# A change to a kernel

A Trainium2 kernel in Tile. Each change is traced through the code before it is run; then its result is given, and at the end why.

## The inputs

From the reference program:

~~~python
D_MODEL = 1024
BATCH = 1
SEQ = 512
DEPTH = 1
NSA_HEADS = 8
NSA_KV_GROUPS = 2
NSA_HEAD_DIM = 64
NSA_WIDTH = NSA_HEADS * NSA_HEAD_DIM
NSA_KV_WIDTH = NSA_KV_GROUPS * NSA_HEAD_DIM
CMP_LEN = 32
CMP_STRIDE = 16
CMP_HIDDEN = 256
SEL_BLOCK = 64
SEL_TOPN = 16
WINDOW = 512
Q_BLOCK = 128
ROPE_THETA = 500000.0
ROPE_DIM = NSA_HEAD_DIM // 4
RET_HEADS = 4
RET_QK_DIM = 128
RET_V_DIM = 256
RET_QK_WIDTH = RET_HEADS * RET_QK_DIM
RET_V_WIDTH = RET_HEADS * RET_V_DIM
RET_CHUNK = 128
RET_ROPE_BASE = 10000.0
RMS_EPS = 1e-6
GN_EPS = 1e-6
PROJ_SIZES = (
    NSA_WIDTH,
    NSA_KV_WIDTH,
    NSA_KV_WIDTH,
    NSA_KV_WIDTH,
    NSA_KV_WIDTH,
    NSA_KV_WIDTH,
    NSA_KV_WIDTH,
    NSA_HEADS * 3,
    NSA_WIDTH,
    RET_QK_WIDTH,
    RET_QK_WIDTH,
    RET_V_WIDTH,
    RET_V_WIDTH,
    D_MODEL,
    D_MODEL,
)
PROJ_TOTAL = sum(PROJ_SIZES)
kernel_name = "hybrid_nsa_retention_gated_block"
_drawn_inputs = setup_inputs
def setup_inputs(seed: int = 0) -> dict:
    key = jax.random.key(seed)
    ks = jax.random.split(key, 16)
    f32 = jnp.float32
    nrm = lambda k, shape, fan_in: jax.random.normal(k, shape, f32) * (fan_in ** -0.5)
    cmp_in = CMP_LEN * NSA_HEAD_DIM
    return {
        "x": jax.random.normal(ks[0], (BATCH, SEQ, D_MODEL), f32),
        "norm_pre": 1.0 + 0.05 * jax.random.normal(ks[1], (D_MODEL,), f32),
        "w_in": nrm(ks[2], (D_MODEL, PROJ_TOTAL), D_MODEL),
        "b_nsa_gate": 0.1 * jax.random.normal(ks[3], (NSA_HEADS * 3,), f32),
        "cmp_pe_k": 0.02 * jax.random.normal(ks[4], (CMP_LEN, NSA_HEAD_DIM), f32),
        "cmp_w1_k": nrm(ks[5], (cmp_in, CMP_HIDDEN), cmp_in),
        "cmp_w2_k": nrm(ks[6], (CMP_HIDDEN, NSA_HEAD_DIM), CMP_HIDDEN),
        "cmp_pe_v": 0.02 * jax.random.normal(ks[7], (CMP_LEN, NSA_HEAD_DIM), f32),
        "cmp_w1_v": nrm(ks[8], (cmp_in, CMP_HIDDEN), cmp_in),
        "cmp_w2_v": nrm(ks[9], (CMP_HIDDEN, NSA_HEAD_DIM), CMP_HIDDEN),
        "w_nsa_o": nrm(ks[10], (NSA_WIDTH, D_MODEL), NSA_WIDTH),
        "w_ret_o": nrm(ks[11], (RET_V_WIDTH, D_MODEL), RET_V_WIDTH),
        "w_out": nrm(ks[12], (D_MODEL, D_MODEL), D_MODEL),
        "norm_post": 1.0 + 0.05 * jax.random.normal(ks[13], (D_MODEL,), f32),
    }
def setup_inputs(seed=0):
    import zlib
    import numpy as np
    out = dict(_drawn_inputs(seed))
    spreads = {}
    factors = {'b_nsa_gate': 8.0, 'cmp_pe_k': 64.0, 'cmp_pe_v': 8.0}
    for name, (base, spread) in spreads.items():
        noise = np.random.default_rng([zlib.crc32(name.encode()), seed]).standard_normal(out[name].shape)
        drawn = base * np.exp(spread * noise) if base else spread * noise
        out[name] = __import__('jax').numpy.asarray(drawn.astype(out[name].dtype))
    for name, factor in factors.items():
        out[name] = (out[name] * factor).astype(out[name].dtype)
    return out
~~~

## The kernel

This version passes the check below. Parts that the changes do not touch are left out, as marked.

~~~python
from contextlib import ExitStack
import numpy as np
import concourse.bass as bass
import concourse.tile as tile
from concourse import mybir
from concourse._compat import with_exitstack
from concourse.masks import make_identity
FT = mybir.dt.float32
FR = mybir.dt.float32r
BF = mybir.dt.bfloat16
AF = mybir.ActivationFunctionType
OP = mybir.AluOpType
AX = mybir.AxisListType
PSUM = bass.MemoryType.PSUM
P = 128
SEQ, D = 512, 1024
NT = SEQ // P
KD = D // P
NEG = -3.0e38
GH = [1.0 - 2.0 ** (-5.0 - h) for h in range(4)]
C_Q, C_A, C_C, C_Z = 0, 512, 1024, 1304
C_QR, C_KR, C_VR, C_ZR, C_MA, C_MB = 1816, 2328, 2840, 3864, 4888, 5912
NR, NW = 4, 9
PLAN = (("Z", 0), ("MA", 0), ("ZR", 0), ("QK", 0), ("VR", 0), ("PAIR", 1), ("VR", 1),
        ("MB", 0), ("NO", 0), ("RO", 0), ("MA", 1), ("NO", 1), ("MB", 1), ("RO", 1))
SEVEN = (("MA", 1), ("MB", 1))
MAIN = 9
LAG, PE_LAG = 55.0, 60.0
TAIL = {"act": 110.0, "dve": 82.0, "pool": 45.0}
MARGIN = 50.0
MARGINS = {"tail_m": 250.0, "tail_qk": 250.0, "att_cmp": 0.0, "att_head": 100.0, "tail_q": 0.0, "tail_zr": 0.0, "split_lo": 100.0, "zr_end": 150.0, "tail_z": 400.0, "splitter": 250.0, "qk_end": 250.0, "ret": 20.0, "x_split": 400.0}
SOON = 2
PSOON = 3
ISSUE = 8.0
SLACK = 700.0
WAKE = 7
SIGN, SIGN_LAG = 4, 22000.0
HOLD_C = 1200.0
EARLY = 1300.0
HOLD = 800.0
OSUMS = (1, 0, 0, 0, 1, 0, 0, 0)
FIRST, NEXT, BESIDE = 6, 19, 4000.0
DVE_BIAS = 500
class Order:
    def __init__(self):
        self.now = 0.0
        self.eng = {"act": 0.0, "dve": 0.0, "pool": 0.0, "dma": 0.0}
        self.ring = 500.0
        self.flying = [0.0] * 8
        self.moving = 0.0
        self.port = 0.0
        self.after = 0.0
        self.cos, self.n = [], 0
        self.flags = set()
    def spawn(self, gen, prio):
        self.cos.append([prio, self.n, 0.0, gen])
        self.n += 1
    def need(self, *names):
        return lambda: all(n in self.flags for n in names)
    def pe(self, cost, r=0.0, after=0.0):
        cost += 0.0 if after else self.after
        self.after = after
        self.now = max(self.now, r + LAG) + cost
        return self.now + 170.0
    def begin(self, e, r=0.0, port=False):
        return max(self.eng[e], r + LAG, self.port if port else 0.0)
    def op(self, e, cost, r=0.0, port=False):
        self.eng[e] = self.begin(e, r, port) + cost + ISSUE
        if port:
            self.port = self.eng[e]
        return self.eng[e] + TAIL[e]
    def dma(self, nbytes, r=0.0, n=1):
        for _ in range(n):
            self.ring = max(self.ring, r + LAG, self.flying.pop(0) + LAG) + 475
            self.beside = self.ring < self.moving
            self.eng["dma"] = max(self.eng["dma"], self.ring + 625) + nbytes / n / (190.0 if self.beside else 380.0)
            self.flying.append(self.eng["dma"] + 910 + BESIDE * self.beside)
        return self.flying[-1]
    def sums(self, e, ns):
        self.moving = max(self.moving, e) + ns
    def run(self):
        while self.cos:
            best = None
            for c in sorted(self.cos, key=lambda c: (c[0]() if callable(c[0]) else c[0], c[1])):
                w, e = c[2] if isinstance(c[2], tuple) else (c[2], None)
                if callable(w):
                    if not w():
                        continue
                    w = 0.0
# ... lines 90 to 92 left out
                if w <= self.now:
                    best = c
                    break
                if best is None or w < best_w:
                    best, best_w = c, w
            assert best is not None, f"nothing can be issued {[c[3].__name__ for c in self.cos]} {sorted(self.flags)}"
            if isinstance(best[2], tuple):
                self.now = max(self.now, best[2][0] + LAG, self.eng[best[2][1]] - SLACK)
            elif not callable(best[2]):
                self.now = max(self.now, best[2] + LAG)
            try:
                best[2] = next(best[3])
                if best[2] is None:
                    best[2] = 0.0
            except StopIteration:
                self.cos.remove(best)
class Ring:
    def __init__(self, items, lag=0.0):
        self.free, self.lag = [(0.0, x) for x in items], lag
    def get(self):
        while not self.free:
            yield lambda: bool(self.free)
        r, x = self.free.pop(0)
        yield r + self.lag
        return x
    def put(self, x, r=0.0):
        self.free.append((r, x))
@with_exitstack
def block_kernel(ctx: ExitStack, tc, x, xT, x0s, ws, small, w2s, norm_post, rope_r, dmask, out):
    nc = tc.nc
    V, S, G, T, DMA = nc.vector, nc.scalar, nc.gpsimd, nc.tensor, nc.sync
    sp = ctx.enter_context(tc.tile_pool(name="small", bufs=1))
    cp = ctx.enter_context(tc.tile_pool(name="const", bufs=1))
    wp = ctx.enter_context(tc.tile_pool(name="wts", bufs=1))
    hp_ = ctx.enter_context(tc.tile_pool(name="hT", bufs=1))
    bp = ctx.enter_context(tc.tile_pool(name="big", bufs=1))
    rp = ctx.enter_context(tc.tile_pool(name="raw", bufs=1))
    dp = ctx.enter_context(tc.tile_pool(name="sums", bufs=1, space=bass.MemoryType.DRAM))
    ep = ctx.enter_context(tc.tile_pool(name="end", bufs=1))
    pp = ctx.enter_context(tc.tile_pool(name="ps", bufs=1, space=PSUM))
    ctx.enter_context(tc.manual_schedule())
    arena_l = bp.tile([P, 28 * 256], FT, name="arena_l", tag="low")
    arena_f = bp.tile([P, 14 * 256], FT, name="arena_f")
    arena_r = bp.tile([P, 70 * 256], FR, name="arena_r")
    def at(kb, n, dt=FT):
        o = int(kb * 256)
        if dt == FR:
            return arena_r[:, o:o + n]
        assert o >= 28 * 256 or o + n <= 28 * 256
        return arena_f[:, o - 28 * 256:o - 28 * 256 + n] if o >= 28 * 256 else arena_l[:, o:o + n]
    def f(ap):
        return ap.bitcast(FT)
    banks = [pp.tile([P, 512], FT, name=f"bank{i}") for i in range(8)]
    ACC, PS, PT, PO = (Ring(b, PE_LAG) for b in (banks[0:2], banks[2:4], banks[4:6], banks[6:8]))
    od = Order()
    def size(a):
        n = 1
        for k in a.shape[1:]:
            n *= k
        return n
    def far(a):
        return a.space == PSUM
    def near(*aps):
        return not any(far(a) for a in aps)
    def part(a, ns):
        return ns if far(a) and a.shape[0] < P else 0
    def act_ns(o, i, k=0):
        return 0.833 * size(o) + (51 + part(i, 110) if far(i) else 93) + 93 * k
    def copy_ns(o, i, k=0):
        return (1.042 if far(i) else 0.521) * size(o) + 69 + 61 * k + part(i, 93)
    def lazy(*vals):
        return sum(v is not None and not isinstance(v, (int, float)) for v in vals)
    def act(o, i, func=AF.Copy, r=0.0, **kw):
        S.activation(o, i, func, **kw)
        return od.op("act", act_ns(o, i, lazy(kw.get("bias"), kw.get("scale"))) + (95 if "accum_out" in kw else 0), r)
    def cp_any(o, i, r=0.0):
        cd = copy_ns(o, i)
        if od.begin("act", r) + act_ns(o, i) <= od.begin("dve", r, near(i)) + cd + DVE_BIAS:
            return act(o, i, r=r)
        V.tensor_copy(o, i)
        return od.op("dve", cd, r, near(i))
    def tt(o, a, b, op, r=0.0, e="dve"):
        (V if e == "dve" else G).tensor_tensor(o, a, b, op=op)
        if op == OP.pow:
            return od.op(e, 300 + 164 * size(o), r, True)
        return od.op(e, (1.042 * size(o) + 69 + max(part(a, 93), part(b, 93))) if e == "dve" else (2.36 * size(o) + 77), r, e == "pool" or near(o, a, b))
    def ts(o, a, s1, s2, op0, op1=None, r=0.0):
        if op1 is None:
            V.tensor_scalar(o, a, s1, None, op0=op0)
        else:
            V.tensor_scalar(o, a, s1, s2, op0=op0, op1=op1)
        return od.op("dve", copy_ns(o, a, lazy(s1, s2)), r, near(o, a))
    def stt(o, a, s, b, op0, op1, r=0.0):
        V.scalar_tensor_tensor(o, a, s, b, op0=op0, op1=op1)
        return od.op("dve", 1.042 * size(o) + 69 + 61 * lazy(s) + max(part(a, 93), part(b, 93)), r, near(o, a, b))
    def recip(o, a, r=0.0):
        V.reciprocal(o, a)
        return od.op("dve", 8.3 * size(o) + 66, r)
    def mm(ps, a, b, start, stop, r=0.0, cost=None):
        T.matmul(ps, a, b, start=start, stop=stop)
        return od.pe(cost or (0.4418 * size(b) + 2 if size(b) > 64 else 112 if a.shape[-1] > 64 else 54), r)
    def tr(ps, a, idn, r=0.0):
        T.transpose(ps, a, idn)
        return od.pe(86 if a.dtype == FR else 108, r, 45.0 if a.dtype == FR else 31.0)
    def mm3(ps, ah, al, bh, bl, first, last, r=0.0):
        mm(ps, ah, bh, first, False, r)
        mm(ps, ah, bl, False, False)
        return mm(ps, al, bh, False, last)
    def sub_split(lo, src, hi, r, e="dve"):
        return tt(lo, src, f(hi), OP.subtract, r, e)
    rsrow = bp.tile([P, SEQ], FT, name="rsrow")
    V.memset(rsrow[:, 0:P], 0.0)
    ident = cp.tile([P, P], FT, name="ident")
    make_identity(nc, ident)
    identr = cp.tile([P, P], FR, name="identr")
    V.tensor_copy(identr, ident)
    sg0 = bp.tile([P, 2048], FT, name="sg")
    identp = sg0[:, 512:640]
    V.tensor_copy(identp.rearrange("p (l c) -> p l c", l=16), ident.rearrange("p (c l) -> p l c", l=16))
    nhalf = cp.tile([P, 4], FT, name="nhalf")
    G.memset(nhalf, -0.5)
    hTh = hp_.tile([P, KD, SEQ], FR, name="hTh")
    hTl = hp_.tile([P, KD, SEQ], FR, name="hTl")
    qT = [at(4 * t, 1024, FR).rearrange("p (h c) -> p h c", h=8) for t in range(NT)]
    kA = at(16, 2048, FR).rearrange("p (b g c) -> p b g c", b=2, g=2)
    kB = at(24, 2048, FR).rearrange("p (b g c) -> p b g c", b=2, g=2)
    VS = at(32, 2048, FR).rearrange("p (t b g s c) -> p t b g s c", t=NT, b=2, g=2, s=2)
    Xs = [at(44 + 8 * i, 2048, FR).rearrange("p (l s c) -> p l s c", l=16, s=2) for i in range(2)]
    PHL = Ring([at(o, 1024, FR) for o in (60, 64, 40)])
    pcz = at(68, 512, FR)
    PC = Ring([pcz[0:96]])
# ... lines 224 to 228 left out
    VR = [Ring([(at(o, 512, FR), at(o + 2, 512, FR)) for o in os]) for os in ((12, 8), ())]
    Rh, Rl = at(40, 512, FR), at(42, 512, FR)
    AHL = Ring([(at(60 + 2 * i, 256, FR), at(61 + 2 * i, 256, FR)) for i in range(2)])
    KNHL = Ring([(at(64 + 2 * i, 256, FR), at(65 + 2 * i, 256, FR)) for i in range(2)])
    gah = at(44, 2048, FR).rearrange("p (j c) -> p j c", j=4)
    gal = at(52, 2048, FR).rearrange("p (j c) -> p j c", j=4)
    MO_H = [at((32 if i < 4 else 36) + 2 * i, 512, FR) for i in range(8)]
    MO_L = [at((60 if i < 4 else 44) + 2 * i, 512, FR) for i in range(8)]
    xTf = [at(2 * k, SEQ) for k in range(KD)]
    xt = [at(o, D) for o in (16, 20, 32, 24)]
    szn = at(0, 2048).rearrange("p (j c) -> p j c", j=4)
    Xk = at(24, 1024).rearrange("p (l g c) -> p l g c", l=16, g=2)
    Xv = at(28, 1024).rearrange("p (l g c) -> p l g c", l=16, g=2)
    KD6 = Ring([at(32 + 3 * i, 768) for i in range(2)])
    KD2 = Ring([at(16 + i, 256) for i in range(2)])
    NAT = Ring([bp.tile([P, 512], FT, name=f"nat{i}") for i in range(4)])
    PR = Ring([at(8 + 2 * i, 512) for i in range(8)])
    SMC = Ring([(at(27, 256).rearrange("p (h c) -> p h c", h=8), at(24, 256).rearrange("p (h c) -> p h c", h=8))])
    rtab = at(28, 512)
    zt = [[at((8 if hp else 30) + 2 * t, 512) for t in range(NT)] for hp in range(2)]
    kf = [at(38 + t, 256) for t in range(NT)]
    GB = Ring([at(16 + 2 * i, 512) for i in range(2)])
    AM = Ring([at(24 + i, 256) for i in range(2)])
    Rf = at(26, 512)
    sgw = [sg0, at(30, 2048)]
    sgs = [sgw[i // 4][:, i % 4 * 512:(i % 4 + 1) * 512] for i in range(8)]
    G1 = []
    SH, low = [], [arena_l]
    def sum_tiles():
        low[0] = t = bp.tile([P, 28 * 256], FR, name="sums", tag="low")
        v = [t[:, i * 1024:(i + 1) * 1024] for i in range(7)] + [at(40, 1024, FR)]
        v = [a.rearrange("p (k c) -> p k c", k=4) for a in v]
        SH.extend(zip(v[0::2], v[1::2]))
    XR, OT = [], []
    loads, off = [], 0
    osums, psums, issued = [], [], [0]
    s02, s1, s3, s21 = (dp.tile([P, n + 16], FT, name=f"s{i}")[:, 0:n] for i, n in enumerate((2048, 1024, 1024, 1024)))
    stab = [s02[:, 0:1024], s1, s02[:, 1024:2048], s3]
    two = lambda a: a.rearrange("p (j n) -> p j n", j=2)
    hsums = [(two(s02), s21.unsqueeze(1).broadcast_to([P, 2, 1024])), (s1, stab[0]), (s3, s1)]
    sload, svoff = {}, []
    tsv = [dp.tile([P, 2064], FT, name=f"t{i}")[:, 0:2048] for i in range(4)]
    mark = sp.tile([P, 1], FT, name="mark")
    for pieces in stream_shape():
        if pieces == "seven":
            b11, b12, b21, b22 = (ws[off + i * P * 1024:off + (i + 1) * P * 1024].rearrange("(p n) -> p n", p=P)
                                  for i in range(4))
            t1, t2, t3, t4 = (t[:, len(svoff) * 1024:(len(svoff) + 1) * 1024] for t in tsv)
            if not svoff:
                for w in (11, 12, 10, 13):
                    sload[len(loads)] = w
                    loads.append((stab[w - 10], [1024]))
            svoff.append(off)
            loads.extend((a, [1024]) for a in (b11, b21, t2, t3, t1, t4, b22))
            off += 4 * P * 1024
            continue
        if pieces in ("pair", "out"):
            b11, b12, b21, b22 = (ws[off + 2 * q * P * 1024:off + (2 * q + 2) * P * 1024]
                                  .rearrange("(j p n) -> p j n", j=2, p=P) for q in range(4))
            t1, t2, t3, t4 = (two(dp.tile([P, 2064], FT, name=f"{pieces}{i}")[:, 0:2048]) for i in range(4))
            (osums if pieces == "out" else psums).extend(
                ((t1, b11), (t3, b12), (t2, b11), (t4, b21), (t1, b12), (t3, b22), (t2, t3), (t4, t2)))
            for n, q in enumerate((b11, t3, t2, t4, t1, b21, b22)):
                if pieces == "pair" and n in (1, 2, 4, 6):
                    sload[len(loads)] = w = {1: 2, 2: 1, 4: 0, 6: 3}[n]
                    loads.append((stab[w], [1024]))
                loads.extend((q[:, j, :], [1024]) for j in range(2))
            off += 8 * P * 1024
            continue
# ... lines 298 to 302 left out
    t1, t2, t3, t4 = map(two, tsv)
    sums = ((t1, b11), (t3, b12), (t2, b11), (t4, b21), (t1, b12), (t3, b22), (t2, t3), (t4, t2))
    seq = [(o, a, i >= 4) for s in (psums, sums, osums) for i, (o, a) in enumerate(s)]
    for i, h in zip((4, 7, 9), hsums):
        seq[i:i] = [(*h, True)]
    def add_sums(n):
        for _ in range(n):
            o, a, add = seq[issued[0]]
            if add:
                G.dma_start(o, a, accum_op=OP.add)
            else:
                G.dma_start(o, a)
            od.sums(od.op("pool", 1000.0), 6000.0 if add else 3500.0)
            issued[0] += 1
    def weight_sums():
        yield od.need("hq")
        G.tensor_copy(mark, last[0])
        od.op("pool", 70.0, last[1])
        add_sums(FIRST)
        yield od.need("hq", "Z0")
        G.tensor_copy(mark, szn[:, 0, 0:1])
        od.op("pool", 70.0, zready[0])
        add_sums(NEXT)
    raws, parts, done = [], [], []
    WC = [tuple(at(44, 4480, FR)[:, (2 * p + i) * 280:(2 * p + i + 1) * 280] for i in range(2)) for p in range(KD)]
    def in_ring(p):
        return min(p, KD) + max(p - 2 * KD, 0) - sum(min(max(p - 2 * i, 0), 2) for i in sload)
    hook = {}
    def load_next():
        i = len(raws)
        if i < len(loads):
            raw = rp.tile([P, 1024], FT, name="raw", tag="raw", bufs=NR)
# ... lines 335 to 348 left out
    SB = {w: (at(o, 1024, FR), at(o + 4, 1024, FR)) for w, o in ((2, 24), (1, 8), (0, 24), (3, 8))}
    sfree = {}
    def used_up(r):
        done.append(r)
    nxt = [0]
    def splitter():
        for i, (_, pieces) in enumerate(loads):
            n = sum(pieces)
            for k in range(2):
# ... lines 358 to 379 left out
                else:
                    hi = wp.tile([P, 512], FR, name="whi", tag="whi", bufs=NW)
                    lo = wp.tile([P, 512], FR, name="wlo", tag="wlo", bufs=NW)
# ... lines 383 to 393 left out
    def split_lo(p, hi, lo, src, vh, vl, r):
        yield lambda: rank(p)() == 0 or od.eng["dve"] <= od.now + SLACK
        yield r
        if sload.get(p // 2, 0) % 10 == 1:
            r = stt(vl, src, -1.0, f(vh), OP.mult, OP.subtract, r)
        else:
            r = sub_split(vl, src, vh, r)
        yield lambda: len(parts) == p
        parts.append((hi, lo, r))
        if p % 2 and len(raws) <= p // 2 + NR:
            load_next()
    used, wanted = [0], [0]
    def rank(p):
        return lambda: 0 if p <= wanted[0] + (PSOON if p in pairp else SOON) else 4
    pairp = range(2 * min(sload) - 4, 2 * sorted(sload)[3] + 6)
    class Block:
        def __init__(self, nk, n):
            self.base, self.nk, self.n = used[0], nk, n
            used[0] += nk
        def views(self, kt):
            hi, lo, r = parts[self.base + kt]
            return hi[:, :self.n], lo[:, :self.n], r
        def ready(self, kt):
            i = self.base + kt
            wanted[0] = max(wanted[0], i)
            return parts[i][2] + PE_LAG if i < len(parts) else (lambda: i < len(parts))
    def nat(blk, t, n, last, lh=None, ll=None, c0=0, wait=None):
        ps = yield from ACC.get()
        lh = lh or (lambda kt: hTh[:, kt, t * P:(t + 1) * P])
        ll = ll or (lambda kt: hTl[:, kt, t * P:(t + 1) * P])
        for kt in range(blk.nk):
            if wait:
# ... lines 426 to 434 left out
    def tra(blk, j, last, mh, ml):
        ps = yield from ACC.get()
        for kt in range(blk.nk):
            yield blk.ready(kt)
            wh, wl, r = blk.views(kt)
            c = slice(j * P, (j + 1) * P)
            mm(ps, wh[:, c], mh(kt), kt == 0, False, r)
            mm(ps, wh[:, c], ml(kt), False, False)
            e = mm(ps, wl[:, c], mh(kt), False, kt == blk.nk - 1)
            if last:
                used_up(e)
        return ps, e
    hT_of = (lambda kt: hTh[:, kt, :]), (lambda kt: hTl[:, kt, :])
    x0 = sg0[:, 0:KD + 256]
    gpk = cp.tile([P, KD], FT, name="gpk")
    gp = x0[:, 0:KD]
    cst = cp.tile([P, NT * 32 + 24 + 32], FT, name="cst")
    ss = cp.tile([P, NT], FT, name="ss")
    rs3 = cp.tile([P, 3, NT], FT, name="rs3")
    xTr, hready = [0.0] * KD, [0.0] * KD
    xr_, rsr, rwr = {}, [0.0], [0.0]
    def load_xT(k):
        c0 = 0 if k else 256
        DMA.dma_start(xTf[k][:, c0:], xT[k * P:(k + 1) * P, c0:])
        xTr[k] = od.dma(P * (SEQ - c0) * 4)
    def load_x(t):
        DMA.dma_start(xt[t], x[t * P:(t + 1) * P, :])
        xr_[t] = od.dma(P * D * 4)
    def h_split():
        for k in range(KD):
            yield lambda: xTr[k] > 0
            for c, v in h_parts(k):
                yield xTr[k], "act"
                e = act(hTh[:, k, c], v, r=xTr[k], scale=gp[:, k:k + 1])
            od.spawn(h_low(k, e), 0)
    def h_parts(k):
        return ((slice(0, 256), x0[:, KD:KD + 256]), (slice(256, 512), xTf[0][:, 256:512])) if k == 0 else ((slice(0, 512), xTf[k]),)
    def h_low(k, e):
        for c, v in h_parts(k):
            yield e, "dve"
            hready[k] = stt(hTl[:, k, c], v, gp[:, k:k + 1], f(hTh[:, k, c]), OP.mult, OP.subtract, e)
        od.flags.add(f"h{k}")
        od.spawn(signed(k, hready[k]), SIGN)
    def signed(k, e):
        if k == 0:
            ts(ngp, gp, -1.0, None, OP.mult)
        yield e + SIGN_LAG, "act"
        v = [x0[:, KD:KD + 256] if k == 0 else xTf[k][:, 0:256], xTf[k][:, 256:512]]
        o = [xTf[k][:, i * 256:(i + 1) * 256] for i in range(2)]
        for i in range(2):
# ... lines 485 to 487 left out
        for t, i in ((stab[2], 1), (stab[1], 1), (s21, 0)) if k < 4 else ((stab[0], 0), (stab[3], 1)):
            DMA.dma_start(t[:, c], o[i])
            od.dma(P * 1024, e)
        signs[0] += 1
        if signs[0] == KD:
            last.extend((o[1][:, 0:1], e))
            od.flags.add("hq")
    ngp = cp.tile([P, KD], FT, name="ngp")
    signs, last = [0], []
    def norms():
# ... lines 498 to 509 left out
        ps = yield from PT.get()
        for t in range(NT):
            e = tr(ps[:, t * P:(t + 1) * P], rs3[:, 0, t:t + 1].broadcast_to([P, P]), ident, rsr[0])
        yield e, "act"
        rwr[0] = act(rsrow, ps, r=e)
        PT.put(ps, rwr[0])
        od.flags.add("rsrow")
    def rs(t, i=0):
        return rs3[:, i, t:t + 1]
    maskp = cp.tile([P, 512], FT, name="maskp")
    cmask = cp.tile([P, NT, 32], FT, name="cmask")
    ropen = cst[:, 0:NT * 32].rearrange("p (t c) -> p t c", t=NT)
    bg = cst[:, NT * 32:NT * 32 + 24]
    gate = cp.tile([P, NT, 24], FT, name="gate")
    kc = cp.tile([P, 2, 2, 32], FR, name="kc")
    vcs = cp.tile([96, 2, 2, 64], FR, name="vcs")
    pes = [cst[:, NT * 32 + 24 + 16 * i:NT * 32 + 40 + 16 * i] for i in range(2)]
    w2 = [at(38 + i, 256).rearrange("p (k r c) -> p k r c", k=2, r=2) for i in range(2)]
    dm = at(20, 512).rearrange("p (h c) -> p h c", h=4)
    def dup(a, n=2):
        return a.unsqueeze(1).broadcast_to([P, n, a.shape[-1]])
    def rope16(v, t, shape, r, e="dve"):
        n = int(np.prod(shape))
        pat = {1: "p (a c) -> p a c", 2: "p (a b c) -> p a b c"}[len(shape)]
        kw = dict(zip("ab", shape))
        t1, t2 = (at(41 + 0.5 * i, n * 16).rearrange(pat, **kw) for i in range(2))
        def bc(a):
            c = a.shape[-1]
            for _ in shape:
                a = a.unsqueeze(1)
            return a.broadcast_to([P, *shape, c])
# ... lines 541 to 546 left out
    def doubled(kn, a, b, kd, r):
        n = (b - a) // 64
        V.tensor_copy(kd.rearrange("p (a r c) -> p a r c", a=n, r=2),
                      kn[:, a:b].rearrange("p (a c) -> p a c", c=64).unsqueeze(2).broadcast_to([P, n, 2, 64]))
        return od.op("dve", 0.53 * n * P + 70, r, True)
    def keysT(kd, off, br, t, r):
        ps = yield from PT.get()
        yield r + PE_LAG
        for g in range(2):
            e = tr(ps[:, g * P:(g + 1) * P], kd[:, off + g * P:off + (g + 1) * P], ident, r)
        yield e, "act"
        v = ps[:, 0:256].rearrange("p (g c) -> p g c", g=2)
# ... lines 559 to 564 left out
    def vals(src, br, t, r):
        for g in range(2):
            sv = src[:, g * 64:(g + 1) * 64]
            e = act(VS[:, t, br, g, g, :], sv, r=r)
            e = sub_split(VS[:, t, br, g, 1 - g, :], sv, VS[:, t, br, g, g, :], e)
        return e
    def tail_a(t, ps, e, ring):
        yield od.need("const", "rs")
        kn = yield from NAT.get()
        yield max(e, constr["rope"], rsr[0]), "act"
        e = act(kn, ps, r=e, scale=rs(t))
# ... lines 576 to 581 left out
        ev = vals(kn[:, 384:512], 0, t, 0.0)
        NAT.put(kn, ev)
        yield e + HOLD
        yield from keysT(kd, 512, 0, t, e)
# ... lines 586 to 632 left out
    def gates():
        yield od.need("C0", "C1", "C2", "C3")
        e = act(gate, gate, AF.Tanh, scale=0.5)
        yield e, "dve"
        ts(gate, gate, 0.25, 0.25, OP.mult, OP.add, e)
        od.flags.add("gate")
    def x_split(i):
        X, xs = (Xk, Xv)[i], Xs[i]
        yield od.need("A0", "A1", "A2", "A3", "edges")
        v = X.rearrange("p l g c -> p l (g c)")
        e = act(xs[:, :, 0, :], v)
        yield e, "dve"
        xr[i] = sub_split(xs[:, :, 1, :], v, xs[:, :, 0, :], e)
        od.flags.add(f"xs{i}")
        if "xs0" in od.flags and "xs1" in od.flags:
            load_rtab(0, max(xr))
# ... lines 649 to 746 left out
    def av(t, g, st, mv, r):
        a = avs[t, g]
        e = mm(a["po"], st, mv, a["n"] == 0, a["n"] == a["total"] - 1, r)
        a["n"] += 1
        a["e"] = e
        return e
    def att_cmp(t):
# ... lines 754 to 765 left out
        mx = sp.tile([P, 8], FT, name="mx", tag="mx", bufs=2)
# ... lines 767 to 773 left out
        zc = sp.tile([P, 8], FT, name="zc", tag="zc", bufs=2)
# ... lines 775 to 845 left out
    def attention():
        for t in reversed(range(NT)):
# ... lines 848 to 854 left out
            for g in range(2):
                for brs in ([(0, 1)] if t <= 1 else [(0,), (1,)]):
                    slots = []
                    stat = sp.tile([P, 3, 4 * len(brs)], FT, name=f"stat{len(brs)}", tag=f"stat{len(brs)}", bufs=3)
# ... lines 859 to 885 left out
    def att_out():
        for t, g in ((t, g) for t in reversed(range(NT)) for g in range(2)):
            yield lambda: (t, g) in avs
            a = avs[t, g]
            po = yield from PO.get()
            a["po"] = po
            od.spawn(att_sum(t, g, po), 1)
# ... lines 893 to 897 left out
        low = yield from NAT.get()
# ... lines 899 to 916 left out
    ATT = tuple(f"att{t}{g}" for t in range(NT) for g in range(2))
# ... lines 918 to 922 left out
        sg = yield from NAT.get()
# ... lines 924 to 933 left out
    def load_rtab(i, r):
        rtr[0] = od.dma(P * 2048, r)
        DMA.dma_start(rtab, rope_r[i // 4, i % 4 * P:(i % 4 + 1) * P, :])
    def tail_qk(hp, t, ps, e, ring=ACC):
# ... lines 938 to 975 left out
    def pair():
        blk = Block(36, 512)
        X, Q = [(yield from ACC.get())], []
        U, Z = (maskp, at(22, 512)), zt[1]
        p1, p7, u1, fr, n_at = [], [], [], {}, (0, 6, 12, 16, 22, 26, 32)
        def quarter(i, j):
            def of(s, m):
                c = slice((1 - i) * 256 + m * P, (1 - i) * 256 + (m + 1) * P)
                return hTh[:, 4 * j + s, c], hTl[:, 4 * j + s, c]
            return of
        def summed(w):
            def of(s, m):
                c = slice(s * 256 + m * P, s * 256 + (m + 1) * P)
                return SB[w][0][:, c], SB[w][1][:, c]
            return of
        def kept(ps, dst, lst, e):
            yield od.need(*ATT)
            yield e, "act"
            lst.append(act(dst, ps, r=e))
        def joined(ps, src, lst, m, e, key, dst):
            yield lambda: len(lst) == 2
            yield max(e, lst[m]), "dve"
            fr[key, m] = e = tt(dst, ps, src, OP.add, max(e, lst[m]))
            return e
        def qk_end(t, ps, src, lst, m, e, key):
            if key == 5:
                yield od.need(f"qkv1{m}")
                e = max(e, qkv[m])
            e = yield from joined(ps, src, lst, m, e, key, U[m])
            if key == 5:
                PS.put(ps, e)
            od.spawn(tail_qk(1, t, U[m], e, None), 1)
# ... lines 1008 to 1029 left out
        for n, (ps, of, so) in enumerate(plan):
# ... lines 1031 to 1083 left out
    def ret(hp, t, ps, e):
# ... lines 1085 to 1165 left out
        mv = sp.tile([P, 2, 2], FT, name="mv", tag="mv", bufs=2)
        rv = sp.tile([P, 2], FT, name="rv", tag="rv", bufs=2)
        for a in range(2):
            st = sp.tile([P, 6], FT, name="st", tag="st", bufs=4)
# ... lines 1170 to 1188 left out
        for a in range(4):
            e = tr(pt[:, a * P:(a + 1) * P], gb[:, a * P:(a + 1) * P], ident)
        GB.put(gb, e)
        yield e, "act"
# ... lines 1193 to 1215 left out
    RETA = tuple(f"ret{hp}{t}" for hp in range(2) for t in range(NT))
    def tail_m(half, i, ps, e):
        if half == 0 and i >= 4:
            yield od.need(f"ret0{i - 4}")
        if half == 1:
            yield od.need(*[f"mg{k}" for k in range(4)])
        yield e, "dve"
        e = tt(sgs[i], ps, rsrow, OP.mult, e)
        ACC.put(ps, e)
        yield e, "act"
        e = act(sgs[i], sgs[i], AF.Tanh, r=e, scale=0.5)
        sgr[i] = e
        od.flags.add(f"sg{half}{i}")
    sgr = [0.0] * 8
    def end_loads():
        t = bp.tile([P, 28 * 256], FT, name="ends", tag="low")
        v = [t[:, o * 256:o * 256 + D] for o in range(0, 28, 4)]
        OT.extend(v[0:4])
        XR.extend([at(30, D), at(34, D), *v[4:7]])
        DMA.dma_start(XR[4], norm_post.rearrange("(o n) -> o n", o=1).broadcast_to([P, D]))
        for t in range(2, 4):
            DMA.dma_start(XR[t], x[t * P:(t + 1) * P, :])
            od.dma(P * 4096)
    def h_sums():
        yield od.need("ga", *RETA)
        sum_tiles()
        for w, i in ((11, 0), (12, 1), (10, 2), (13, 3)):
            SB[w] = tuple(a.rearrange("p k c -> p (k c)") for a in SH[i])
            sfree[w] = max(gar[0], gbr[0])
        od.flags.add("sums")
    sblk = []
    def product(blk, n, mh, ml, wait):
        ps = yield from ACC.get()
# ... lines 1249 to 1264 left out
    def seven(name, half):
        if not sblk:
            sblk.append(Block(8, 512))
            for _ in range(8):
# ... lines 1269 to 1275 left out
        for n, (m, summed) in enumerate(ops):
            mh, ml = SH[m] if summed else m
            ps, e = yield from product(blk, n, mh, ml, summed)
            od.spawn(seven_end(st, n, ps, e), 1)
    def seven_end(st, n, ps, e):
        yield lambda: st.get("done", 0) == n
        v = ps.rearrange("p (m c) -> p m c", m=2)
        if n == 0:
            st["u"] = yield from NAT.get()
            yield e, "act"
            st["ur"] = act(st["u"], ps, r=e)
# ... lines 1287 to 1290 left out
        if n == 3:
            st["w"] = yield from NAT.get()
        yield max(e, st["ur"], st.get("wr", 0.0)), "dve"
        u, w = st["u"], st.get("w")
        uv = u.rearrange("p (m c) -> p m c", m=2)
        r = max(e, st["ur"])
        def gate_of(i, j, b, r):
            c = slice((1 - i) * 256, (2 - i) * 256)
            bv = b.rearrange("p (m c) -> p m c", m=2)
            if st["off"]:
                sg = [(sgw[1].rearrange("p (f c) -> p f c", f=4)[:, 2 * j:2 * j + 2, c], v, bv)]
            elif j:
                sg = [(at(38, 1024).rearrange("p (f c) -> p f c", f=2)[:, :, c], v, bv)]
            else:
                sg = [(G1[m][:, c].unsqueeze(1), v[:, m:m + 1, :], bv[:, m:m + 1, :]) for m in range(2)]
            for g, a, b in sg:
                r = tt(g, a, b, OP.add, r)
            return [g for g, _, _ in sg], r
        sg = None
# ... lines 1310 to 1350 left out
    def ga_split():
        es = []
        for j in range(4):
            yield od.need(f"qkend{j // 2}", *ATT)
            yield qend[j // 2], "act"
            es.append(act(gah[:, j, :], szn[:, j, :], r=qend[j // 2]))
        for j in range(4):
            yield od.need(f"qkend{2 + j // 2}")
            yield max(es[j], qend[2 + j // 2]), "dve"
            gar[0] = sub_split(gal[:, j, :], szn[:, j, :], gah[:, j, :], max(es[j], qend[2 + j // 2]))
        od.flags.add("ga")
    gar = [0.0]
    def tail_ya(half, ft, ps, e):
        yield od.need(f"sg{half}{ft}")
        yield max(e, sgr[ft]), "dve"
        a = (sgs, G1)[half][ft]
        e = stt(a, a, 1.0, ps, OP.add, OP.mult, e)
        ACC.put(ps, e)
        od.flags.add(f"ya{half}{ft}")
    def tail_yb(half, ft, ps, e):
        yield od.need(f"ya{half}{ft}", f"sg{half}{4 + ft}")
        yield max(e, sgr[4 + ft]), "dve"
        e = stt(sgs[4 + ft], sgs[4 + ft], 1.0, ps, OP.add, OP.mult, e)
        ACC.put(ps, e)
        a = (sgs, G1)[half][ft]
        e = tt(a, a, sgs[4 + ft], OP.add, e)
        if half:
# ... lines 1378 to 1382 left out
    RS = Ring([rsrow[:, 0:256], rsrow[:, 256:512]])
    sor = [[0.0] * 4 for _ in range(2)]
    def mo_split(k, a, n, r):
        e = act(MO_H[k][:, 0:n], a[:, 0:n], r=r)
        yield e, "dve"
        e = sub_split(MO_L[k][:, 0:n], a[:, 0:n], MO_H[k][:, 0:n], e)
        od.flags.add(f"mg{k}")
        return e
    def s_split(i, c, a, r):
        e = act(hTh[:, i, c], a, r=r)
        yield e, "dve"
        return sub_split(hTl[:, i, c], a, hTh[:, i, c], e)
    def s_early(s):
        yield od.need("end00", "end01", "end10", "end11")
        t = yield from RS.get()
        yield 0.0, "dve"
        e = tt(t, sgs[s][:, 0:256], sgs[s][:, 256:512], OP.subtract)
        yield e, "act"
        sor[0][s] = yield from s_split(2 * s + 1, slice(0, 256), t, e)
        RS.put(t, sor[0][s])
        od.flags.add(f"se{s}")
    def s_late(s, r):
        yield r, "dve"
        m0, m1, t = sgs[s], G1[s], sgs[4 + s]
        e = tt(t[:, 0:256], m1[:, 256:512], m0[:, 256:512], OP.subtract, r)
        e = stt(t[:, 256:512], t[:, 0:256], -1.0, m0[:, 0:256], OP.mult, OP.subtract, e)
# ... lines 1409 to 1417 left out
        yield e, "act"
        s4r[s] = e = yield from s_split(2 * s + 1, slice(256, 512), m0[:, 256:512], e)
        od.flags.add(f"s4{s}")
        if all(f"s4{i}" in od.flags for i in range(4)):
            for t in range(2):
                DMA.dma_start(at(30 + 4 * t, D), x[t * P:(t + 1) * P, :])
                od.dma(P * 4096, max(s4r))
    s4r = [0.0] * 4
    mor = [0.0] * 8
    G1.extend([maskp, at(28, 512), at(38, 512), at(40, 512)])
    ss2 = cp.tile([P, NT, 2], FT, name="ss2")
    p1, p7 = [], []
    def keep(ps, lst, e, dst=None):
        if dst is None:
            dst = yield from NAT.get()
        else:
            yield od.need("s42", "s43")
        yield e, "act"
        e = act(dst, ps, r=e)
        lst.append((dst, e))
    def tail_o(t, i, ps, e, plus=None):
# ... lines 1439 to 1452 left out
        if i:
            e = ts(ss2[:, t, 1:2], ss2[:, t, 1:2], ss2[:, t, 0:1], 4e-6, OP.add, OP.add, ea)
            r2 = sp.tile([P, 1], FT, name="rr", tag="rr", bufs=4)
            er = tt(r2, ss2[:, t, 1:2], nhalf[:, 0:1], OP.pow, e, "pool")
            od.flags.add(f"pow{t}")
        tt(o, src, XR[4][:, hc], OP.mult, ea)
        if not i:
            return
        yield er, "dve"
# ... lines 1462 to 1465 left out
        for a, b in ((0, 512), (512, D)) if t != 1 else ((0, 384), (384, 768), (768, D)):
            e = stt(OT[t][:, a:b], OT[t][:, a:b], r2, XR[t][:, a:b], OP.mult, OP.add, er)
            DMA.dma_start(out[t * P:(t + 1) * P, a:b], OT[t][:, a:b])
    free = {}
    def out_seven():
        blk = Block(28, 512)
        X = [(yield from PS.get()), (yield from PS.get())]
        Q = [(yield from PS.get()), (yield from PS.get())]
        Y, u1 = [], []
        def quarter(i, j):
            def of(s, m):
                c = slice(i * 256 + m * P, i * 256 + (m + 1) * P)
                return MO_H[4 * j + s][:, c], MO_L[4 * j + s][:, c]
            return of, lambda s: (f"mg{4 * j + s}", mor, 4 * j + s)
        def summed(w):
            def of(s, m):
                c = slice(w % 2 * 256 + m * P, w % 2 * 256 + (m + 1) * P)
                return hTh[:, 2 * s + w // 2, c], hTl[:, 2 * s + w // 2, c]
            return of, lambda s: (f"sl{s}", sor[1], s) if w < 2 else (f"se{s}", sor[0], s) if w == 2 else (f"s4{s}", s4r, s)
# ... lines 1485 to 1487 left out
        for n, (ps, (of, src)) in enumerate(plan):
# ... lines 1489 to 1518 left out
            for m in range(2):
# ... lines 1520 to 1525 left out
                elif n == 2:
                    od.spawn(keep(ps[m], u1, e, G1[2 + m]), 1)
                elif n == 3:
                    od.spawn(tail_o(2 + m, 0, ps[m], e, (u1, m)), 1)
# ... lines 1530 to 1533 left out
    def flip():
        yield 0.0, "act"
        act(XR[4][:, 512:D], XR[4][:, 512:D], scale=-1.0)
    def masks():
        G.memset(maskp, 0.0)
        G.affine_select(out=maskp[:, 384:512], in_=maskp[:, 384:512], compare_op=OP.is_ge, fill=-NEG, base=0,
                        pattern=[[-1, P]], channel_multiplier=1)
        G.memset(cmask, 0.0)
        G.affine_select(out=cmask, in_=cmask, compare_op=OP.is_ge, fill=NEG, base=-31,
                        pattern=[[P, NT], [-16, 32]], channel_multiplier=1)
        for g in range(2):
            G.tensor_copy(vcs[:, g, 1 - g, :], maskp[0:96, 0:64])
            G.tensor_copy(vcs[64:96, g, g, :], maskp[64:96, 0:64])
            G.tensor_copy(pcz[64:96, g * 256:(g + 1) * 256], maskp[64:96, 0:256])
    def edges():
        yield od.need("rs")
        yield rsr[0] + 200.0
        for X in (Xk, Xv):
            G.memset(X[64:128, :, :, 31:32], 0.0)
            od.op("pool", 65)
        G.tensor_copy(gpk, gp)
        od.op("pool", 80)
        od.flags.add("edges")
    def const_loads():
        DMA.dma_start(cst, small)
        constr["rope"] = od.dma(P * 736)
        DMA.dma_start(at(38, 512), w2s)
        od.dma(P * 2048)
        od.flags.add("const")
    constr = {}
    def main():
        blk = Block(8, 512)
        acc = []
        for ring in (PS, PS, PO, PO):
            acc.append((ring, (yield from ring.get())))
        for k in range(KD):
            yield lambda: xTr[k] > 0
            yield xTr[k] + 1000.0
# ... lines 1572 to 1574 left out
            for i, (lh, w) in enumerate(((hTh, wh), (hTl, wh), (hTh, wl))):
                for t in range(NT):
                    if i == 1 and t == 0:
                        yield od.need(f"h{k}")
                        yield hready[k] + PE_LAG
                    e = mm(acc[t][1], lh[:, k, t * P:(t + 1) * P], w, k + i == 0, k + i == KD + 1, r)
                    if k == KD - 1 and i == 2:
                        od.spawn(tail_a(t, acc[t][1], e, acc[t][0]), 1)
                yield
            used_up(e)
        blk = Block(8, 280)
        for t in range(NT):
            ps, e = yield from nat(blk, t, 280, t == NT - 1)
            od.spawn(tail_c(t, ps, e), 1)
        for i in range(2):
# ... lines 1590 to 1593 left out
        for t in reversed(range(NT)):
            ps, e = yield from nat(blk, t, 512, t == 0)
            od.spawn(tail_q(t, ps, e), 1)
        for i in range(2):
# ... lines 1598 to 1638 left out
    for _ in range(WAKE):
# ... lines 1640 to 1674 left out
def stream_shape():
    yield [512, 512]
    yield from [[1024]] * 3
    yield from [[560]] * 4
    yield from [[1024]] * (4 + 8)
    for b in PLAN:
        yield from ["seven"] if b in SEVEN else ["pair"] if b[0] == "PAIR" else [[1024]] * (2 if b[0] == "NO" else 4)
    yield "out"
# ... lines 1683 to 1686 left out
    def quarters(w):
        return [a for r in range(2) for c in range(2) for a in pair(w[r * 512:(r + 1) * 512, c * 512:(c + 1) * 512])]
# ... lines 1689 to 1715 left out
def kernel(**inputs):
# ... lines 1717 to 1720 left out
    def add(name, a):
        a = np.ascontiguousarray(a)
        arrays[f"in_{name}_dram"] = a
        args.append(nc.dram_tensor(f"in_{name}_dram", a.shape, mybir.dt.from_np(a.dtype), kind="ExternalInput").ap())
# ... lines 1725 to 1731 left out
    add("small", np.concatenate([rope_n.reshape(NT, P, 32).transpose(1, 0, 2).reshape(P, NT * 32),
                                 np.tile(np.asarray(inputs["b_nsa_gate"]).reshape(1, 24), (P, 1)), *pes], axis=1))
    w2 = [np.asarray(inputs[f"cmp_w2_{n}"]).reshape(2, P, 64).transpose(1, 0, 2) for n in "kv"]
# ... lines 1735 to 1738 left out
    args.append(nc.dram_tensor("out_0_dram", (SEQ, D), FT, kind="ExternalOutput").ap())
# ... lines 1740 to 1744 left out
~~~

## The check

Each version is built for the chip and then run in the instruction-level simulator with its race detector on. The run must end, and the outputs must be finite and agree with the reference within bounds. A version can fail by a data race, a semaphore race, a deadlock, NaN or inf, wrong values, a read of memory that it has not written, or a refusal by the build. The simulator fills memory that was never written with NaN and refuses most reads of bytes that still belong to an earlier tile. Tile gives a tile its slot at its first write; tiles of one tag take their slots in the order in which the code first writes them, while other ready work may be reordered; a deadlock over slots is found when the kernel is built.

## Change 1, to the kernel above

~~~diff
--- before.py
+++ after.py
@@ -121,6 +121,17 @@
 def block_kernel(ctx: ExitStack, tc, x, xT, x0s, ws, small, w2s, norm_post, rope_r, dmask, out):
     nc = tc.nc
     V, S, G, T, DMA = nc.vector, nc.scalar, nc.gpsimd, nc.tensor, nc.sync
+    nc.alloc_sbuf_tensor("room", [P, 58 * 256], FT)
+    low, made = nc.sbuf_base - 58 * 1024, {}
+    def words(kb, n, dt=FT):
+        key = int(kb * 1024), n, dt
+        if key not in made:
+            made[key] = nc.alloc_sbuf_tensor_at(f"{'words' if dt == FT else 'shorts'}{key[0]}_{n}", [P, n], dt,
+                                                offset=low + key[0])
+        return made[key].ap()
+    def short(a):
+        kb, n = next(k[:2] for k, t in made.items() if t.name == a.tensor.name)
+        return bass.AP(tensor=words(kb / 1024, n, FR).tensor, offset=a.offset, ap=a.ap)
     sp = ctx.enter_context(tc.tile_pool(name="small", bufs=1))
     cp = ctx.enter_context(tc.tile_pool(name="const", bufs=1))
     wp = ctx.enter_context(tc.tile_pool(name="wts", bufs=1))
@@ -131,15 +142,13 @@
     ep = ctx.enter_context(tc.tile_pool(name="end", bufs=1))
     pp = ctx.enter_context(tc.tile_pool(name="ps", bufs=1, space=PSUM))
     ctx.enter_context(tc.manual_schedule())
-    arena_l = bp.tile([P, 28 * 256], FT, name="arena_l", tag="low")
-    arena_f = bp.tile([P, 14 * 256], FT, name="arena_f")
     arena_r = bp.tile([P, 70 * 256], FR, name="arena_r")
     def at(kb, n, dt=FT):
         o = int(kb * 256)
         if dt == FR:
             return arena_r[:, o:o + n]
-        assert o >= 28 * 256 or o + n <= 28 * 256
-        return arena_f[:, o - 28 * 256:o - 28 * 256 + n] if o >= 28 * 256 else arena_l[:, o:o + n]
+        assert o + n <= 42 * 256
+        return words(kb, n)
     def f(ap):
         return ap.bitcast(FT)
     banks = [pp.tile([P, 512], FT, name=f"bank{i}") for i in range(8)]
@@ -192,6 +201,8 @@
         T.matmul(ps, a, b, start=start, stop=stop)
         return od.pe(cost or (0.4418 * size(b) + 2 if size(b) > 64 else 112 if a.shape[-1] > 64 else 54), r)
     def tr(ps, a, idn, r=0.0):
+        if a.tensor.name.startswith("words"):
+            ps, a, idn = ps.bitcast(FR), short(a), identr if idn is ident else identp
         T.transpose(ps, a, idn)
         return od.pe(86 if a.dtype == FR else 108, r, 45.0 if a.dtype == FR else 31.0)
     def mm3(ps, ah, al, bh, bl, first, last, r=0.0):
@@ -206,8 +217,8 @@
     make_identity(nc, ident)
     identr = cp.tile([P, P], FR, name="identr")
     V.tensor_copy(identr, ident)
-    sg0 = bp.tile([P, 2048], FT, name="sg")
-    identp = sg0[:, 512:640]
+    sg0 = words(50, 2048)
+    identp = words(52, 128, FR)
     V.tensor_copy(identp.rearrange("p (l c) -> p l c", l=16), ident.rearrange("p (c l) -> p l c", l=16))
     nhalf = cp.tile([P, 4], FT, name="nhalf")
     G.memset(nhalf, -0.5)
@@ -241,7 +252,7 @@
     Xv = at(28, 1024).rearrange("p (l g c) -> p l g c", l=16, g=2)
     KD6 = Ring([at(32 + 3 * i, 768) for i in range(2)])
     KD2 = Ring([at(16 + i, 256) for i in range(2)])
-    NAT = Ring([bp.tile([P, 512], FT, name=f"nat{i}") for i in range(4)])
+    NAT = Ring([words(42 + 2 * i, 512) for i in range(4)])
     PR = Ring([at(8 + 2 * i, 512) for i in range(8)])
     SMC = Ring([(at(27, 256).rearrange("p (h c) -> p h c", h=8), at(24, 256).rearrange("p (h c) -> p h c", h=8))])
     rtab = at(28, 512)
@@ -253,10 +264,9 @@
     sgw = [sg0, at(30, 2048)]
     sgs = [sgw[i // 4][:, i % 4 * 512:(i % 4 + 1) * 512] for i in range(8)]
     G1 = []
-    SH, low = [], [arena_l]
+    SH = []
     def sum_tiles():
-        low[0] = t = bp.tile([P, 28 * 256], FR, name="sums", tag="low")
-        v = [t[:, i * 1024:(i + 1) * 1024] for i in range(7)] + [at(40, 1024, FR)]
+        v = [words(4 * i, 1024, FR) for i in range(7)] + [at(40, 1024, FR)]
         v = [a.rearrange("p (k c) -> p k c", k=4) for a in v]
         SH.extend(zip(v[0::2], v[1::2]))
     XR, OT = [], []
@@ -445,7 +455,7 @@
                 used_up(e)
         return ps, e
     hT_of = (lambda kt: hTh[:, kt, :]), (lambda kt: hTl[:, kt, :])
-    x0 = sg0[:, 0:KD + 256]
+    x0 = words(50, KD + 256)
     gpk = cp.tile([P, KD], FT, name="gpk")
     gp = x0[:, 0:KD]
     cst = cp.tile([P, NT * 32 + 24 + 32], FT, name="cst")
@@ -524,7 +534,8 @@
     kc = cp.tile([P, 2, 2, 32], FR, name="kc")
     vcs = cp.tile([96, 2, 2, 64], FR, name="vcs")
     pes = [cst[:, NT * 32 + 24 + 16 * i:NT * 32 + 40 + 16 * i] for i in range(2)]
-    w2 = [at(38 + i, 256).rearrange("p (k r c) -> p k r c", k=2, r=2) for i in range(2)]
+    w2s_ = at(38, 512)
+    w2 = [w2s_[:, i * 256:(i + 1) * 256].rearrange("p (k r c) -> p k r c", k=2, r=2) for i in range(2)]
     dm = at(20, 512).rearrange("p (h c) -> p h c", h=4)
     def dup(a, n=2):
         return a.unsqueeze(1).broadcast_to([P, n, a.shape[-1]])
@@ -1228,8 +1239,7 @@
         od.flags.add(f"sg{half}{i}")
     sgr = [0.0] * 8
     def end_loads():
-        t = bp.tile([P, 28 * 256], FT, name="ends", tag="low")
-        v = [t[:, o * 256:o * 256 + D] for o in range(0, 28, 4)]
+        v = [at(o, D) for o in range(0, 28, 4)]
         OT.extend(v[0:4])
         XR.extend([at(30, D), at(34, D), *v[4:7]])
         DMA.dma_start(XR[4], norm_post.rearrange("(o n) -> o n", o=1).broadcast_to([P, D]))
@@ -1557,7 +1567,7 @@
     def const_loads():
         DMA.dma_start(cst, small)
         constr["rope"] = od.dma(P * 736)
-        DMA.dma_start(at(38, 512), w2s)
+        DMA.dma_start(w2s_, w2s)
         od.dma(P * 2048)
         od.flags.add("const")
     constr = {}
~~~

### Trace

1. The diff, hunk by hunk.
- Hunk 1: raw SBUF tensor "room" of 58 KiB per partition, outside every pool. `words(kb, n, dt)` makes one named tensor per key (byte offset, n, dtype) at `low + key[0]`. `short(a)` builds an FR tensor over the same bytes as `a`.
- Hunk 2: tiles `arena_l` (tag "low", 28 KiB) and `arena_f` (14 KiB) go; fp32 `at` returns `words(kb, n)`.
- Hunk 3: `tr` on an operand named "words..." bitcasts `ps` to FR, reads `short(a)`, and takes `identr` or `identp`.
- Hunk 4: `sg0` becomes `words(50, 2048)`, `identp` becomes `words(52, 128, FR)`.
- Hunk 5: the four `NAT` tiles become `words(42 + 2 * i, 512)`.
- Hunk 6: `sum_tiles` uses `words(4 * i, 1024, FR)` in place of tile "sums".
- Hunk 7: `x0` becomes `words(50, KD + 256)`.
- Hunks 8 and 10: `w2s_ = at(38, 512)`; `w2` slices it and the DMA writes it.
- Hunk 9: `end_loads` uses `at(o, D)` in place of tile "ends".

2. Space. Removed: tag "low" 28 KiB, `arena_f` 14 KiB, `sg` 2048 × 4 = 8 KiB, four `nat` tiles of 2 KiB = 8 KiB, in all 58 KiB. Added: "room", 58 × 256 × 4 = 59392 bytes = 58 KiB. The SBUF total is unchanged.

3. Layout inside "room". fp32 `at` covers KiB 0 to 42 under `assert o + n <= 42 * 256`. The highest printed uses: `at(41.5, n * 16)` in `rope16`, `at(40, 512)` ending at 42, `kf[3] = at(41, 256)` ending at 42, `at(38, 1024)` ending at 42. All lay inside the old 14 KiB `arena_f`, so the assert holds for them. `NAT` takes 42–44, 44–46, 46–48, 48–50. `sg0` takes 50–58, ending at byte 59392. `identp` at KiB 52 equals the old `sg0[:, 512:640]`, since 512 × 4 bytes = 2 KiB. `x0` takes 264 × 4 = 1056 bytes from KiB 50 and stops short of `identp`. No bytes that were disjoint now overlap.

4. Names on the same bytes. The old code had one tile per region, with views. The new code has several tensors on one range:
- KiB 0–8: `words0_512` (`xTf[0]`), `words2048_512` (`xTf[1]`), `words0_2048` (`szn`), later `shorts0_1024` (`SH`) and `words0_1024` (`OT[0]`).
- KiB 16–20: `words16384_512` (`GB`, `PR`), `words16384_1024` (`xt[0]`, later `XR[2]`), `words16384_256` (`KD2`).
- KiB 50 on: `words51200_2048` (`sg0`), `words51200_264` (`x0`), `shorts53248_128` (`identp`).
Equal keys return the same tensor through `made`, so `rtab` and `G1[1]` are both `words28672_512`.

5. Is each plain read made under the name that wrote it? The `w2s` load writes `w2s_` and `w2` reads slices of it: one name. `h_split` reads `x0` and `xTf[k]`; `load_xT` writes `xTf[k]`, and the load of `x0` is left out. `gp` is a slice of `x0`. `s_late` loads `at(30 + 4 * t, D)` and `XR[0]`, `XR[1]` are `at(30, D)`, `at(34, D)`: the same keys. `gate_of` writes through `at(38, 1024)` while `tail_yb` reads `G1[2] = at(38, 512)` and `G1[3] = at(40, 512)`. Those are different names on the same bytes; what `seven_end` does between them is left out.

6. The transposes through `short`. `doubled` writes `kd` with `V.tensor_copy` under `words32768_768` (ring item 0) or `words35840_768` (item 1). `keysT` calls `tr(ps[:, g * P:(g + 1) * P], kd[:, off + g * P:...], ident, r)`. With `off = 512`, g = 0 reads columns 512–640 and g = 1 reads 640–768, the last column of the tensor. The name starts with "words", so TensorE reads `shorts32768_768`. No instruction writes under that name: it is made inside `short` and only read. In `ret`, `gb` is written as `words16384_512` or `words18432_512` and read as the matching "shorts" tensor, a = 0 to 3, columns 0–512. The bytes do hold written data. Two questions follow: is the VectorE write ordered before the TensorE read, and does the simulator accept bytes last written under another name? The Trainium skill, "Trainium Architecture — The Big Picture", states that the engines run independently and meet only through semaphores, so the order must come from a wait that Tile emits. The `yield r + PE_LAG` in `keysT` only sets issue order. Whether Tile's tracking follows addresses across two raw tensors is decided in no printed line.

7. Waits that go with the removed blocks. Tag "low" had one slot: "sums" could first be written only after every access to `arena_l`, and "ends" only after every access to "sums". Both hand-overs are gone. Writes to `SH` are issued after `od.need("ga", *RETA)`, and `ga_split` reads `szn` on ScalarE and VectorE before setting "ga"; flags order issue, not completion. In `end_loads`, `XR[4] = v[6]` (KiB 24–28) is written by a DMA over `shorts24576_1024`, which TensorE reads as `SH[3][0]`; `XR[2]`, `XR[3]` cover `SH[2]`. These orders now rest on the same address tracking as step 6. If tracking is by name only, a race is likely, and it may come early: `kd` against `shorts32768_768`.

8. Operand legality in `tr`. `ps.bitcast(FR)`, `short(a)` and the identity are all FR, four bytes, at aligned offsets; `short` keeps `a.offset` and `a.ap`, and the row length `n` is equal, so dim 0 steps one row. `identp` is written by `V.tensor_copy` under its FR name, as `identr` is. The data operand differs: `kd` and `gb` are produced as fp32 and consumed as FR. A builder check that FR operands be written as FR would see a name with no writer. The Trainium skill does not state such a check.

9. Does an unconverted call meet the FR `identp`? In `norms`, `a` is a view of `rs3` with `ident`, both FT and unchanged. A call with `identp` and an operand outside "words" would mix dtypes; the callers of `identp` are left out. A "words" operand with any third identity would be given `identp`; no printed call does that.

10. Values. The kernel splits operands into FR high and low parts (`act` into `hTh`, then `sub_split` with `f(hi)`), which shows that a write to FR drops bits. The converted transposes now read full fp32 bits as FR. If the read truncates, the low parts taken after the transpose in `keysT` and `ret` lose their content, and keys and retention outputs carry FR precision only. If a transpose passes bits through, nothing changes. The Trainium skill, "PSUM — Partial Sum Buffer", says transposes write the input dtype uncast, which favours pass-through; the same page says only that an fp32 transpose sets the written-bits, and a transpose output here is read, not accumulated onto, in the printed lines.

11. Weighing. Space and layout close in steps 2 and 3. Four suspicions stay open, none certain from the printed lines. A build refusal over the FR operand would be met first. Next comes the order between differently named tensors on the same bytes (steps 6 and 7), then a refused read under a name that never wrote, then lost precision (step 10). The read through `shorts32768_768` happens on every schedule in `tail_a`, and it is the first access where writer and reader of live data carry different names: `V.tensor_copy(kd...)` writes, `T.transpose` reads, and no printed line places a wait between them by name. The slot hand-overs that guarded the largest reuses are deleted with nothing printed in their place. Byte ownership is a rule stated for tiles, and these tensors are not tiles, so the missing order ranks above the refused read. The forecast is a data race between the VectorE write of `kd` and the TensorE transpose, with a pass the next most likely result if tracking follows addresses.

Verdict before the run: it fails with a data race (chance of passing: 36 in 100).

### Result

The version read memory that it had not written, or went out of bounds.

~~~text
RuntimeError: Attempt to read data for sbuf tensor words38912_512_176 (id: 68) accessed memory that's potentially conflicting with
  - words38912_1024_4324 (line 129, id: 543)
~~~

## Trying a fix

Step 5 found this. `words38912_1024` is the tensor that `gate_of` writes; `words38912_512` is `G1[2]`'s key, shared with `w2s_`. `G1[3]` has the same slip. The repair must give writer and readers one name; slicing both from `at(38, 1024)` leaves every instruction unchanged.

~~~diff
--- before.py
+++ after.py
@@ -1435,5 +1435,5 @@
     s4r = [0.0] * 4
     mor = [0.0] * 8
-    G1.extend([maskp, at(28, 512), at(38, 512), at(40, 512)])
+    G1.extend([maskp, at(28, 512), *(at(38, 1024)[:, i * 512:(i + 1) * 512] for i in range(2))])
     ss2 = cp.tile([P, NT, 2], FT, name="ss2")
     p1, p7 = [], []
~~~

Both halves now lie in `words38912_1024`, at the same bytes as before, so reads through `G1` and writes through `gate_of` share one name. Shapes, costs and space stay equal. The remaining risk is a left-out line that spells these bytes another way, or a later fault hidden behind this read. The printed uses of `XR`, `OT`, `sgs` and `SH` each keep one name, so a pass is likelier than not. Chance of passing: 77 in 100.

The patched version passed the check.

The pass confirms that one tensor behind `G1[2]` and `G1[3]` removes the refusal and that no later read is refused. The patched version was not run on a chip. The patch moves no byte, adds no instruction and gives up nothing of the change, so it mostly quiets the check. `gate_of` writes `at(38, 1024)` only in its `elif j:` branch; writing through `G1[2]` and `G1[3]` there is another place to mend. The message names the two tensors but not the reading instruction, and part of `seven_end` is left out, so which read through `G1` is refused first is inferred.

## Why change 1 failed

The runs bear out one rule: the simulator can refuse a read of bytes under one tensor name when a tensor of another name holds them, and this reaches raw tensors too. It does not refuse every second name: the transposes of the patched version still read `kd` through `shorts32768_768`.

Before the change, the wide view and both halves were views of one tile, `arena_f`, so writer and reader had one name. The addresses are the same in the failing and the patched version and hold the intended gates, so on the code's evidence only the checker objects to this read; whether both builds emit the same waits was not compared.

The trace in hindsight. Step 5 reached the place, then left it open because part of `seven_end` is left out. It also missed the likely earlier reader: `tail_ya` is printed whole and, with `half = 1` and `ft = 2`, reads `G1[ft]` before any write of its own.

Step 11 never ranked this pair. It assumed that "Byte ownership is a rule stated for tiles, and these tensors are not tiles"; the message refutes that. The refused read that it did rank was one "under a name that never wrote", but the refused name is also `w2s_`, which the load in `const_loads` writes. The change itself gave a hint: `w2s_` was introduced to give writer and reader one name at KiB 38, and `G1` was not treated alike.

The forecast race of `kd` against `shorts32768_768`, the removed "low" hand-overs of step 7, and the FR doubts of steps 8 and 10 all stand unchanged in the patched version, so the check finds no fault in them; that settles nothing about the chip. The sums of steps 2 and 3 recount correctly.

To carry over. When views of one tile are replaced by separately named tensors keyed by offset, length and dtype, list every range that is written under one name and read under another, and follow each to its first read. Here `at(38, 1024)` against `at(38, 512)` was refused by the simulator although the bytes were the same.
